# Reordered prologue loads, PE and DVE prologue steps, and FFN operand sums in the hybrid conv/S5 block

A Trainium2 kernel in raw Bass, reviewed for correctness before it was run.

## The reference

~~~python
import math
import jax, jax.numpy as jnp
from jax import lax
import numpy as np
D_MODEL = 1024
BATCH = 1
SEQ = 2048
DEPTH = 1
CONV_WIDTH = D_MODEL // 2
CONV_KERNEL = 31
SSM_WIDTH = D_MODEL // 2
SSM_GROUP = 16
SSM_GROUPS = SSM_WIDTH // SSM_GROUP
SSM_STATE = 64
FFN_HIDDEN = ((8 * D_MODEL + 3 * 256 - 1) // (3 * 256)) * 256
IN_COLS = 2 * CONV_WIDTH + SSM_WIDTH + 2 * D_MODEL
N_MOD = 6
EPS = 1e-6
DT_MIN = 1e-3
DT_MAX = 1e-1
kernel_name = "hybrid_conv_s5_gated_block"
def rmsnorm(x, g):
    x32 = x.astype(jnp.float32)
    y = x32 * lax.rsqrt(jnp.mean(x32 * x32, axis=-1, keepdims=True) + EPS)
    return (y * g.astype(jnp.float32)).astype(x.dtype)
def layernorm(x, g, b):
    x32 = x.astype(jnp.float32)
    mu = jnp.mean(x32, axis=-1, keepdims=True)
    var = jnp.mean(jnp.square(x32 - mu), axis=-1, keepdims=True)
    y = (x32 - mu) * lax.rsqrt(var + EPS)
    return (y * g.astype(jnp.float32) + b.astype(jnp.float32)).astype(x.dtype)
def conformer_conv(u_glu, conv_w, conv_b, ln_g, ln_b, w_proj):
    a, gate = jnp.split(u_glu, 2, axis=-1)
    u = a * jax.nn.sigmoid(gate)
    y = lax.conv_general_dilated(
        u, conv_w[:, None, :].astype(u.dtype), window_strides=(1,),
        padding=[(CONV_KERNEL - 1, 0)],
        dimension_numbers=("NWC", "WIO", "NWC"),
        feature_group_count=CONV_WIDTH) + conv_b
    y = jax.nn.silu(layernorm(y, ln_g, ln_b))
    return y @ w_proj
def _scan_combine(e1, e2):
    a1r, a1i, b1r, b1i = e1
    a2r, a2i, b2r, b2i = e2
    ar = a2r * a1r - a2i * a1i
    ai = a2r * a1i + a2i * a1r
    br = a2r * b1r - a2i * b1i + b2r
    bi = a2r * b1i + a2i * b1r + b2i
    return (ar, ai, br, bi)
def s5_mixer(u, a_re, a_im, b_re, b_im, c_re, c_im, d, log_dt, w_glu):
    bsz, seq, _ = u.shape
    f32 = jnp.float32
    u32 = u.astype(f32).reshape(bsz, seq, SSM_GROUPS, SSM_GROUP)
    ar, ai = a_re.astype(f32), a_im.astype(f32)
    dt = jnp.exp(log_dt.astype(f32))[:, None]
    mag = jnp.exp(dt * ar)
    e_re, e_im = mag * jnp.cos(dt * ai), mag * jnp.sin(dt * ai)
    n_re, n_im = e_re - 1.0, e_im
    den = ar * ar + ai * ai
    q_re = (n_re * ar + n_im * ai) / den
    q_im = (n_im * ar - n_re * ai) / den
    br32, bi32 = b_re.astype(f32), b_im.astype(f32)
    bb_re = q_re[..., None] * br32 - q_im[..., None] * bi32
    bb_im = q_re[..., None] * bi32 + q_im[..., None] * br32
    bu_re = jnp.einsum("bsgh,gph->bsgp", u32, bb_re)
    bu_im = jnp.einsum("bsgh,gph->bsgp", u32, bb_im)
    abar_re = jnp.broadcast_to(e_re, bu_re.shape)
    abar_im = jnp.broadcast_to(e_im, bu_re.shape)
    _, _, x_re, x_im = lax.associative_scan(
        _scan_combine, (abar_re, abar_im, bu_re, bu_im), axis=1)
    y = (jnp.einsum("bsgp,ghp->bsgh", x_re, c_re.astype(f32))
         - jnp.einsum("bsgp,ghp->bsgh", x_im, c_im.astype(f32)))
    y = y.reshape(bsz, seq, SSM_WIDTH) + d.astype(f32) * u.astype(f32)
    y = jax.nn.gelu(y).astype(u.dtype)
    za, zb = jnp.split(y @ w_glu, 2, axis=-1)
    return za * jax.nn.sigmoid(zb)
def setup_inputs(seed: int = 0) -> dict:
    key = jax.random.key(seed)
    ks = jax.random.split(key, 32)
    f32 = jnp.float32
    L, D, G, P, H = DEPTH, D_MODEL, SSM_GROUPS, SSM_STATE, SSM_GROUP
    def nrm(k, shape, fan_in):
        return jax.random.normal(k, shape, f32) * fan_in ** -0.5
    def gain(k, shape):
        return 1.0 + 0.05 * jax.random.normal(k, shape, f32)
    n_idx = jnp.arange(P, dtype=f32)
    a_re = -0.5 + 0.01 * jax.random.normal(ks[8], (L, G, P), f32)
    a_im = math.pi * n_idx[None, None, :] + 0.01 * jax.random.normal(ks[9], (L, G, P), f32)
    log_dt = jax.random.uniform(ks[10], (L, G), f32, math.log(DT_MIN), math.log(DT_MAX))
    return {
        "x": jax.random.normal(ks[0], (BATCH, SEQ, D), f32),
        "c": jax.random.normal(ks[1], (BATCH, D), f32),
        "w_ada": nrm(ks[2], (L, D, N_MOD * D), D) * 0.5,
        "b_ada": 0.02 * jax.random.normal(ks[3], (L, N_MOD * D), f32),
        "norm1_g": gain(ks[4], (L, D)),
        "w_in": nrm(ks[5], (L, D, IN_COLS), D),
        "conv_w": nrm(ks[6], (L, CONV_KERNEL, CONV_WIDTH), CONV_KERNEL),
        "conv_b": 0.02 * jax.random.normal(ks[7], (L, CONV_WIDTH), f32),
        "conv_ln_g": gain(ks[11], (L, CONV_WIDTH)),
        "conv_ln_b": 0.02 * jax.random.normal(ks[12], (L, CONV_WIDTH), f32),
        "conv_proj": nrm(ks[13], (L, CONV_WIDTH, D), CONV_WIDTH),
        "ssm_a_re": a_re,
        "ssm_a_im": a_im,
        "ssm_b_re": nrm(ks[14], (L, G, P, H), 2 * H),
        "ssm_b_im": nrm(ks[15], (L, G, P, H), 2 * H),
        "ssm_c_re": nrm(ks[16], (L, G, H, P), P),
        "ssm_c_im": nrm(ks[17], (L, G, H, P), P),
        "ssm_d": jax.random.normal(ks[18], (L, SSM_WIDTH), f32),
        "ssm_log_dt": log_dt,
        "ssm_glu": nrm(ks[19], (L, SSM_WIDTH, 2 * D), SSM_WIDTH),
        "w_out": nrm(ks[20], (L, D, D), D),
        "norm2_g": gain(ks[21], (L, D)),
        "w_ffn_in": nrm(ks[22], (L, D, 2 * FFN_HIDDEN), D),
        "w_ffn_out": nrm(ks[23], (L, FFN_HIDDEN, D), FFN_HIDDEN),
        "final_g": gain(ks[24], (D,)),
    }
def reference(x, c, w_ada, b_ada, norm1_g, w_in, conv_w, conv_b, conv_ln_g, conv_ln_b,
              conv_proj, ssm_a_re, ssm_a_im, ssm_b_re, ssm_b_im, ssm_c_re, ssm_c_im,
              ssm_d, ssm_log_dt, ssm_glu, w_out, norm2_g, w_ffn_in, w_ffn_out, final_g):
    c_act = jax.nn.silu(c)
    split_pts = [2 * CONV_WIDTH, 2 * CONV_WIDTH + SSM_WIDTH, 2 * CONV_WIDTH + SSM_WIDTH + D_MODEL]
    for l in range(DEPTH):
        mod = (c_act @ w_ada[l] + b_ada[l])[:, None, :]
        sh1, sc1, g1, sh2, sc2, g2 = jnp.split(mod, N_MOD, axis=-1)
        h = rmsnorm(x, norm1_g[l]) * (1.0 + sc1) + sh1
        z = h @ w_in[l]
        u_conv, u_ssm, gl_conv, gl_ssm = jnp.split(z, split_pts, axis=-1)
        y_conv = conformer_conv(u_conv, conv_w[l], conv_b[l], conv_ln_g[l],
                                conv_ln_b[l], conv_proj[l])
        y_ssm = s5_mixer(u_ssm, ssm_a_re[l], ssm_a_im[l], ssm_b_re[l], ssm_b_im[l],
                         ssm_c_re[l], ssm_c_im[l], ssm_d[l], ssm_log_dt[l], ssm_glu[l])
        merged = jax.nn.sigmoid(gl_conv) * y_conv + jax.nn.sigmoid(gl_ssm) * y_ssm
        x = x + g1 * (merged @ w_out[l])
        h = rmsnorm(x, norm2_g[l]) * (1.0 + sc2) + sh2
        f_gate, f_up = jnp.split(h @ w_ffn_in[l], 2, axis=-1)
        x = x + g2 * ((jax.nn.silu(f_gate) * f_up) @ w_ffn_out[l])
    return rmsnorm(x, final_g)
_drawn_inputs = setup_inputs
def setup_inputs(seed=0):
    import zlib
    import numpy as np
    out = dict(_drawn_inputs(seed))
    spreads = {}
    factors = {'b_ada': 3.234,
     'norm1_g': 8.0,
     'conv_b': 8.0,
     'conv_ln_g': 8.0,
     'conv_ln_b': 25.82,
     'ssm_a_re': 64.0,
     'ssm_a_im': 64.0,
     'ssm_b_re': 64.0,
     'ssm_b_im': 64.0,
     'ssm_c_re': 64.0,
     'ssm_c_im': 64.0,
     'ssm_log_dt': 64.0,
     'norm2_g': 3.82}
    for name, (base, spread) in spreads.items():
        noise = np.random.default_rng([zlib.crc32(name.encode()), seed]).standard_normal(out[name].shape)
        drawn = base * np.exp(spread * noise) if base else spread * noise
        out[name] = __import__('jax').numpy.asarray(drawn.astype(out[name].dtype))
    for name, factor in factors.items():
        out[name] = (out[name] * factor).astype(out[name].dtype)
    return out
~~~

## The kernel before

This version passed the check below.

Parts that the change does not touch are left out, as marked.

~~~python
from contextlib import ExitStack
import numpy as np
import concourse.bass as bass
from concourse import mybir
ALU = mybir.AluOpType
ACT = mybir.ActivationFunctionType
F32 = mybir.dt.float32
F32R = mybir.dt.float32r
BF16 = mybir.dt.bfloat16
I32 = mybir.dt.int32
P = 128
EPS = 1e-6
class Steps:
    def __init__(self, sem, stages):
        self.sem, self.at, self.names, self.next = sem, {}, dict(stages), {}
        total = 0
        for stage, names in stages:
            self.next[stage] = 0
            for name in names:
                total += 1
                assert (stage, name) not in self.at, name
                self.at[stage, name] = total
# ... lines 23 to 32 left out
def build(nc, x, c, w_ada, b_ada, norm1_g, w_in, conv_w, conv_b, conv_ln_g, conv_ln_b, conv_proj,
          ssm_a_re, ssm_a_im, ssm_b_re, ssm_b_im, ssm_c_re, ssm_c_im, ssm_d, ssm_log_dt, ssm_glu,
          w_out, norm2_g, w_ffn_in, w_ffn_out, final_g, out):
    SEQ, D = x.shape[1], x.shape[2]
    TAPS, CW = conv_w.shape[1], conv_w.shape[2]
    G, NST, HG = ssm_b_re.shape[1:]
    FF = w_ffn_out.shape[1]
    SW = G * HG
    TB = 512
    NB = SEQ // TB
    TT = TB // P
    KD = D // P
    KC = CW // P
    KS = SW // P
    KF = FF // P
    T = P // HG
    NC = TB // T
    GQ = 512 // NC
    NQ = G // GQ
    GT = P // HG
    HALO = TAPS - 1
    CH = 1024
    HALF = D // 2
    ADA = 8
    SLABS = [(k, h, r) for h in range(2) for r in range(2) for k in range(2)]
    RAW, SPL = 3, 2
    SSM = 4
# ... lines 60 to 64 left out
    FIRST_CHUNKS = [[("us", pair_, half) for half in range(2) for pair_ in range(KS // 2)] + sum(conv_chunks, [])]
    FIRST_CHUNKS += [conv_chunks[0] + ssm_chunks[0:2] + conv_chunks[1] + ssm_chunks[2:4] + conv_chunks[2]
                     + conv_chunks[3]] * (NB - 1)
    WEIGHT_CHUNKS = [("in", o_gl + i * P) for i in range(2 * KD)]
# ... lines 69 to 72 left out
    WEIGHT_CHUNKS = [first + WEIGHT_CHUNKS for first in FIRST_CHUNKS]
    NW = len(WEIGHT_CHUNKS[0])
    NA = KD + 1
    PIECES = [("mul", 0, 0), ("mul", 0, 1)]
    for k in range(1, NA):
        PIECES += [(op, k, half) for op in ("mul", "add") for half in range(2)]
    PIECE_AT = []
# ... lines 80 to 90 left out
    NG = SEQ // (2 * TB)
    NPAIR = KF
    PRODUCTS = ["B11", "T1", "T2", "B21", "T3", "B22", "T4"]
    WEIGHTS = ["A11", "S1", "S2", "A12", "S3", "S4", "A22"]
    N1 = NG * NPAIR
    KH = KD // 2
    ROWS_FROM = 12
    T_FROM = 2
    OUT = ["M1", "M7", "M2", "M6", "M5", "M3", "M4"]
    KH2 = KF // 2
    NP = 7 * NG
    N2 = NP * KH2
    OW, HR = 4, 7
    TAIL = 3
    QUARTER = {"M1": "a", "M7": "c", "M2": "b", "M6": "c", "M5": "a", "M3": "b", "M4": "d"}
    SUMMED = ["M7", "M6", "M5", "M3"]
    TSUMS = ["T1", "T3", "T2", "T4"]
    B_OF = {"M1": (0, 0), "M2": (1, 0), "M3": (1, 1), "M7": "T3", "M6": "T2", "M5": "T1", "M4": "T4"}
    K_PARTS = [(k, min(k + 3, KF // 2)) for k in range(0, KF // 2, 3)]
    OUT_BANKS = [[7, 0, 2, 4], [1, 3, 5, 6]]
    assert NB == 2 * NG and NPAIR % 2 == 0
    x2_d = nc.dram_tensor("x2_scratch", (SEQ, D), F32).ap()
    hid_d = nc.dram_tensor("hid_scratch", (FF, SEQ), F32).ap()
    tsum_d = nc.dram_tensor("tsum_scratch", (KH2 * P, 4, HALF), F32).ap()
    us_d = nc.dram_tensor("us_scratch", (SW, T, NC), F32).ap()
    ys_d = nc.dram_tensor("ys_scratch", (SW, T, NC), F32).ap()
    wt_d = nc.dram_tensor("wt_scratch", (P, G, P), F32).ap()
    vk_d = nc.dram_tensor("vk_scratch", (P, G, 2, P), F32).ap()
# ... lines 119 to 126 left out
    with ExitStack() as ctx:
# ... lines 128 to 269 left out
        bank = [ctx.enter_context(nc.psum_tensor(f"bank{i}", [P, 512], F32)) for i in range(8)]
        Z, Q = [0, 1, 2, 3], [4, 5, 6, 7]
        def sem(name):
            return ctx.enter_context(nc.semaphore(name))
        R = range
# ... lines 275 to 279 left out
        GY, GE = [9] + [8] * (NB - 1), [13] * NB
        pair = lambda p: (2 * p, 2 * p + 1)
        gl = lambda lo, hi: [f"gl{i}" for i in R(lo, hi)]
        TURN = [[0, 1, 2], [3, 4, 5], [6, 7], []]
        MADE = ["g1", "sh2", "sc2", "g2"]
# ... lines 285 to 299 left out
            for p in R(KD // 2):
                ln, zb = [["ln1"], ["ln2"], [], []][p], [f"zb{m}" for m in pair(p)]
                names += [f"za{m}" for m in pair(p)] + (ln + zb if b else zb + ln)
            names += ad(b) + [f"cp{m}" for m in R(KD)]
            for f in R(2):
                for j in R(KD // 2):
                    names += [f"oc{f}{j}"] if j < KD // 2 - 1 else [f"o{f}{i}" for i in R(TT)]
                    names += [f"h{k}" for k in TURN[j]] if f == 0 else []
            return names
        pe_pro = ["vc", "ada1", "v1", "v0", "ada3", "sums0", "h0", "h1", "mt0", "h2", "h3", "A0", "ada5", "bx", "sums1", "A1",
                  "mt1", "h4", "h5", "h6", "h7", "v2"]
        pe_mix = [pe_steps(b) for b in R(NB)]
        tensor = Steps(sem("tensor_done"), [("pro", pe_pro)] + list(enumerate(pe_mix)))
        def act_steps(b):
            if b == 0:
                names = [f"us{m}" for m in R(KS)] + ["ug0"] + [f"wt{n}" for n in R(8)] + ["mk", "kr", "kt", "ug1", "ug2"]
                names += [f"kk{n}" for n in R(8)] + ["ka", "sk", "ck", "ug3"] + [f"S{q}" for q in R(NQ)]
            else:
                names = ["ug0", "us0", "us1", "ug1", "us2", "us3", "ug2"] + [f"S{q}" for q in R(NQ)] + ["ug3"]
            names += gl(0, GY[b])
# ... lines 320 to 333 left out
        CONV = [[tiles_01[:20], tiles_01[20:26], tiles_01[26:] + tiles_23[:-14], tiles_23[-14:]]]
# ... lines 335 to 364 left out
        FIXED = {"ln1": 6, "ln2": 7, "za2": 5, "za3": 6, "za6": 7, "za7": 6, "ad0": 4, "ad1": 5}
# ... lines 366 to 434 left out
        ENDS = [(0, 2), (2, TT)]
# ... lines 436 to 439 left out
        ORDER = [["T1", "T2", "T3", "B22", "T4"], PRODUCTS]
        SUMS = ["T1", "T2", "T3", "B22", "T4"]
# ... lines 442 to 488 left out
        SECOND = {3: [0, 1], 5: [2, 3], 7: [4, 5, 6, 7]}
        block = ctx.enter_context(nc.Block())
        @block.vector
        def _(dve):
            v = nc.vector
            def link(ins, name=None):
                mark["n"] = mark.get("n", 0) + 1
                ins.then_inc(pro_v, 1)
                dve.wait_ge(pro_v, mark["n"])
                if name:
                    mark[name] = mark["n"]
            dve.wait_ge(consts, 7)
            TWO_PI = 2 * np.pi
            c1_ = float(np.float32(6.28125))
            c2_ = float(np.float32(TWO_PI - 6.28125))
            MAGIC = float(1.5 * 2 ** 23)
            PI_ = float(np.float32(3.1415925))
# ... lines 506 to 522 left out
            def low(lo, src, hi, stage, step):
                v.tensor_tensor(lo, src, hi.bitcast(F32), ALU.subtract).then_inc(*vec.step(stage, step))
            def norm_mean(stage):
                dve.wait_ge(*scal.after(stage, "ns3"))
                v.tensor_scalar(ss[:], ss[:], 1.0 / D, EPS, ALU.mult, ALU.add).then_inc(*vec.step(stage, "nms"))
            def norm_root(stage):
                dve.wait_ge(*scal.after(stage, "nsd"))
                v.reciprocal(rs[:], sd[:]).then_inc(*vec.step(stage, "nr"))
# ... lines 531 to 549 left out
            def slab_step(n, j):
# ... lines 551 to 558 left out
                else:
                    link(v.scalar_tensor_tensor(out=sums, in0=ada[n % ADA][:, j, :], scalar=cact[:, k:k + 1],
                                                in1=sums, op0=ALU.mult, op1=ALU.add),
                         f"slab{n}" if j == KD // 2 - 1 else None)
            def slab_sum(n):
                for j in R(KD // 2):
                    slab_step(n, j)
            def modulation_half(half):
                dve.wait_ge(*tensor.after("pro", f"sums{half}"))
                link(v.tensor_copy(modrow[half][:], mod_bank[half][0:2, :]), f"modrow{half}")
                dve.wait_ge(*tensor.after("pro", f"mt{half}"))
# ... lines 570 to 575 left out
            slab_sum(0)
            dve.wait_ge(*tensor.after("pro", "v1"))
            for cols in (slice(0, 6 * KD), slice(7 * KD, nv_rows)):
                link(v.tensor_copy(vt[:, cols], bank[7][:, cols]), "vt")
            dve.wait_ge(*tensor.after("pro", "v0"))
            link(v.tensor_copy(sv[:, 0:2, :].rearrange("p a g -> p (a g)"), bank[3][:, 0:2 * G]), "poles")
            ar, ai, dt, th, lg, ph, t0, t1 = (sv[:, n, :] for n in R(8))
            qr, qi, nr, den = (sv[:, n, :] for n in R(8, 12))
            dve.wait_ge(*scal.after("pro", "dt"))
            link(v.tensor_tensor(lg, dt, ar, ALU.mult))
            link(v.tensor_tensor(th, dt, ai, ALU.mult))
            reduce_angle(th, th, t0)
            slab_sum(2)
            norm_mean("pro")
            link(v.tensor_tensor(t0, ar, ar, ALU.mult))
            link(v.tensor_tensor(t1, ai, ai, ALU.mult))
            link(v.tensor_tensor(den, t0, t1, ALU.add))
            link(v.reciprocal(den, den))
            norm_root("pro")
            link(v.tensor_tensor(jexp[:], iota_f[:, 0:T + 1].unsqueeze(2).broadcast_to([P, T + 1, G]),
                                 lg.unsqueeze(1).broadcast_to([P, T + 1, G]), ALU.mult))
            angles(jarg[:, 0, :, :], jarg[:, 1, :, :], jtmp[:], th, T + 1, "jargs")
            modulation_half(0)
            for k in R(KH):
                h_split("pro", k)
                slab_step(4, k)
            slab_sum(6)
            slab_sum(7)
            flat2 = lambda a: a[:].rearrange("p a b -> p (a b)")
            dve.wait_ge(*scal.after("pro", "cj"))
            link(v.tensor_tensor(jer[:], jexp[:], jer[:], ALU.mult))
# ... lines 607 to 626 left out
            first, second, part = grouped(4), grouped(5), grouped(6)
            dve.wait_ge(*tensor.after("pro", "bx"))
            link(v.tensor_tensor(b1[:], first, by_h(qr), ALU.mult))
            link(v.tensor_tensor(ptmp[:], first, by_h(qi), ALU.mult))
# ... lines 631 to 637 left out
            for s in R(T):
# ... lines 639 to 644 left out
                link(v.tensor_tensor(wm[:, :, s, :], wm[:, :, s, :], part, ALU.add))
            dve.wait_ge(*tensor.after("pro", "v2"))
            link(v.tensor_copy(cwt[:].rearrange("p m t -> p (m t)"), bank[7][:, 0:KC * TAPS]), "cwt")
            link(v.tensor_scalar(ph, th, float(T), None, ALU.mult))
# ... lines 649 to 684 left out
            gated(0, 2)
            def x_sum(g, name):
                a, op, b_ = {"T1": ("B12", ALU.subtract, "B11"), "T2": ("X22", ALU.subtract, "T1"),
                             "T3": ("T2", ALU.subtract, "B11"), "B22": ("T2", ALU.add, "T1"),
# ... lines 689 to 696 left out
                if name == "T2":
                    dve.wait_ge(xsum_done, xsum_count(g, "T1"))
                if name == "T3":
                    dve.wait_ge(xsum_done, xsum_count(g, "T2"))
                    if g == 0:
                        wait_self(NB - 1, f"hl{KH - 1}")
                if name == "B22":
                    dve.wait_ge(xlo_done, xcount(g, "T1"))
                if name == "T4":
                    dve.wait_ge(xlo_done, xcount(g, "B21")) if g else wait_self(NB - 1, f"hl{KD - 1}")
# ... lines 707 to 711 left out
            def mixers(b, last=False):
# ... lines 713 to 806 left out
                def channel_sum(dst, src, name):
                    sums = bank[4][:]
                    v.tensor_tensor(sums, src[:, 0, :], src[:, 1, :], ALU.add).then_inc(*vec.step(b, f"{name}1"))
                    wait_self(b, f"{name}1")
                    v.tensor_tensor(sums, sums, src[:, 2, :], ALU.add).then_inc(*vec.step(b, f"{name}2"))
                    wait_self(b, f"{name}2")
                    v.tensor_tensor(dst, sums, src[:, 3, :], ALU.add).then_inc(*vec.step(b, f"{name}3"))
                wait_self(b, f"c{TAPS - 1}_{KC - 1}")
                channel_sum(dt_[2][:], yc, "s1")
                if b == 0:
# ... lines 817 to 821 left out
                gated_ssm(*R(0 if b else 1, 2))
                dve.wait_ge(*scal.after(b, f"sq{KC - 1}"))
                channel_sum(dt_[3][:], sq, "s2")
                dve.wait_ge(*scal.after(b, "ns3"))
# ... lines 826 to 889 left out
            last_residual = mixers(NB - 1, last=True)
            def sum_of(q, n, dst, product_, other, i):
                dve.wait_ge(product_done, 7 * q + i + 1)
                if n:
                    dve.wait_ge(sum_done, 7 * q + n)
                v.tensor_tensor(dst[:], product_[:], other[:], ALU.add).then_inc(sum_done, 1)
            def hidden(q, c):
                dve.wait_ge(gate_done, 2 * q + 1 + c)
                dve.wait_ge(sum_done, 7 * q + (7, 5)[c])
# ... lines 899 to 926 left out
            x_low(0, "T4")
            for q in R(N1):
                g, n = divmod(q, NPAIR)
                rp, part = divmod(n - ROWS_FROM, 2)
                norm = g < NG - 1 and 0 <= rp < 4
                sums = g < NG - 1 and n == NPAIR - 2
                ending = g < NG - 1 and n == NPAIR - 1
                if ending:
                    x_low(g + 1, "B11")
                dve.wait_ge(copy_done, q + 1)
                sum_of(q, 0, fsum2, bank[2], fcopy, 2)
                sum_of(q, 1, fsum4, bank[1], fsum2, 2)
                t_sums = g == NG - 1 and T_FROM <= n < T_FROM + KH2
                if t_sums:
                    t_sum(n - T_FROM, "T1")
                    t_sum(n - T_FROM, "T3")
                if norm and part == 0:
                    dve.wait_ge(rows_act, 3 * rp + 2)
                    v.tensor_scalar(ss2[:, 0:2], ss2[:, 0:2], 1.0 / D, EPS, ALU.mult, ALU.add).then_inc(rows_dve, 1)
                if ending:
                    x_low(g + 1, "T1")
                sum_of(q, 2, bank[3], bank[3], fcopy, 3)
                if sums:
                    x_sum(g + 1, "T1")
                if ending:
                    x_low(g + 1, "T2")
                sum_of(q, 3, fsum2, bank[4], fsum2, 4)
                sum_of(q, 4, bank[1], bank[1], fsum2, 4)
                if q == N1 - 1:
                    hid_low(0)
                    hid_low(1)
                if t_sums:
                    t_sum(n - T_FROM, "T2")
                if sums:
                    x_sum(g + 1, "T2")
                if ending:
                    x_low(g + 1, "B21")
                sum_of(q, 5, bank[5], bank[5], fsum4, 5)
                hidden(q, 1)
                if ending:
                    x_low(g + 1, "T3")
                sum_of(q, 6, bank[6], bank[6], fsum2, 6)
                hidden(q, 0)
                if sums:
                    x_sum(g + 1, "T3")
                if t_sums:
                    t_sum(n - T_FROM, "T4")
                if norm and part == 0:
                    dve.wait_ge(rows_act, 3 * rp + 3)
                    v.reciprocal(rs2[:, 0:2], sd2[:, 0:2]).then_inc(rows_dve, 1)
                    dve.wait_ge(rows_dve, 4 * rp + 2)
                    for i in R(2):
                        v.tensor_scalar(row_pair[:, i, :], row_pair[:, i, :], rs2[:, i:i + 1], None, ALU.mult)\
                            .then_inc(rows_dve, 1)
                if ending:
                    x_sum(g + 1, "B22")
                    x_sum(g + 1, "T4")
                    x_low(g + 1, "B22")
                    x_low(g + 1, "T4")
            def hid_sum(n):
                p, k = divmod(n, KH2)
                g, name = p // 7, OUT[p % 7]
                if name not in SUMMED:
                    return
                a, b_, c_, d_ = (quarter[x][:, k, :] for x in "abcd")
# ... lines 992 to 1043 left out
            def gate_u3(g, i):
# ... lines 1045 to 1047 left out
                dve.wait_ge(*outs.after(g, f"U3 gated{i}"))
                v.tensor_tensor(row, row, ws, ALU.add).then_inc(*outs.step(g, f"U3 rows{i}"))
            def final_over(g, half):
                blk = 2 * g + half
# ... lines 1052 to 1062 left out
            def end_rows(n):
# ... lines 1064 to 1072 left out
                for i in R(lo_, hi_):
                    row = x3[1][i][:, 0:HALF]
                    v.scalar_tensor_tensor(out=row, in0=row, scalar=rs[:, i:i + 1], in1=fgb[:, 0:HALF],
                                           op0=ALU.mult, op1=ALU.mult).then_inc(*end_dve.step(n, f"row{i}"))
            for n in R(N2):
                p, k = divmod(n, KH2)
# ... lines 1079 to 1098 left out
                    combine(NP - 1, i)
                end_rows(n)
        @block.scalar
        def _(act):
            s = nc.scalar
            def load_xs(src, row, tiles=R(TT)):
                for i in tiles:
                    act.dma_start(xs[:, i, :], src[bass.ds(row + i * P, P), :]).then_inc(xs_in, 16)
            act.dma_start(nat_c[:], c[0].rearrange("(k p) -> k p", p=P)).then_inc(c_in, 16)
            act.dma_start(sv[:, 2, :], ssm_log_dt[0].partition_broadcast(P)).then_inc(log_dt_in, 16)
            load_xs(x_d, 0)
            for n, (row, src) in enumerate(((6 * KD, c[0]), (0, b_ada[0]), (7 * KD, norm1_g[0]), (8 * KD, norm2_g[0]),
                                            (9 * KD, conv_b[0]), (9 * KD + KC, conv_ln_g[0]),
                                            (9 * KD + 2 * KC, conv_ln_b[0]))):
                k = src.shape[0] // P
                act.dma_start(nat_v[row:row + k, :], src.rearrange("(k p) -> k p", p=P)).then_inc(vectors_in, 16)
            def norm_stats(stage, n_loads):
                act.wait_ge(xs_in, n_loads)
                for i in R(TT):
                    if i:
                        act.wait_ge(*scal.after(stage, f"ns{i - 1}"))
                    s.activation(junk[:], xs[:, i, :], ACT.Square, accum_out=ss[:, i:i + 1])\
                        .then_inc(*scal.step(stage, f"ns{i}"))
                act.wait_ge(*vec.after(stage, "nms"))
                s.activation(sd[:], ss[:], ACT.Sqrt).then_inc(*scal.step(stage, "nsd"))
# ... lines 1124 to 1129 left out
                h_staged(stage[kh][0][:, j, :], turned, k).then_inc(*scal.step(b, f"hh{k}"))
                h_staged(xc_hi[("B11", "B21")[kh]][:, j, :], turned, k).then_inc(*scal.step(b, f"h{k}"))
            def h_tile(stage, k, which):
                act.wait_ge(*tensor.after(stage, f"h{k}"))
                turned = bank[plan[stage, f"h{k}"]][:]
                for dst, step in ((h_hi[:, k, :], f"hh{k}"), (turned, f"h{k}")):
                    s.activation(dst, turned, ACT.Identity, scale=scale[which][:, k:k + 1],
                                 bias=mod[:, 2 * which * KD + k:2 * which * KD + k + 1])\
                        .then_inc(*scal.step(stage, step))
            for n, src in enumerate((ssm_a_re[0], ssm_a_im[0])):
                for half in R(2):
                    act.dma_start(nat_a[n * G:(n + 1) * G, half * NST:(half + 1) * NST], src).then_inc(poles_in, 16)
            for n in R(2):
                for a in R(2):
                    act.dma_start(nat_b[n][:, a, :, :], (ssm_b_re, ssm_b_im)[(n + a) % 2][0]).then_inc(bx_in, 16)
            act.wait_ge(consts, 7)
            act.wait_ge(x2_out[1], 1)
            s.activation(sd[:, 0:1], half_pi[:], ACT.Silu).then_inc(*scal.step("pro", "pre"))
            act.wait_ge(*tensor.after("pro", "vc"))
            act.wait_ge(*scal.after("pro", "pre"))
            s.activation(cact, bank[6][:, 0:KD], ACT.Silu).then_inc(*scal.step("pro", "cs"))
            act.wait_ge(log_dt_in, 16)
            s.activation(sv[:, 2, :], sv[:, 2, :], ACT.Exp).then_inc(*scal.step("pro", "dt"))
            norm_stats("pro", 64)
            act.wait_ge(*vec.after("pro", "nr"))
            for i in R(TT):
                s.activation(xs[:, i, :], xs[:, i, :], ACT.Copy, scale=rs[:, i:i + 1]).then_inc(*scal.step("pro", f"nx{i}"))
            act.wait_ge(pro_v, mark["scale00"])
            for k in R(KH):
                h_tile("pro", k, 0)
            act.wait_ge(pro_v, mark["jargs"])
            s.activation(jexp[:], jexp[:], ACT.Exp).then_inc(*scal.step("pro", "ej"))
            s.activation(mag_t[:], sv[:, 4, :], ACT.Exp, scale=float(T)).then_inc(*scal.step("pro", "m8"))
            s.activation(jei[:], jarg[:, 0, :, :], ACT.Sin).then_inc(*scal.step("pro", "sj"))
            s.activation(jer[:], jarg[:, 1, :, :], ACT.Sin, bias=half_pi[:, 0:1]).then_inc(*scal.step("pro", "cj"))
            act.wait_ge(pro_v, mark["scale01"])
            for k in R(KH, KD):
                h_tile("pro", k, 0)
# ... lines 1168 to 1174 left out
            def angle_turns():
                act.wait_ge(*scal.after("pro", "m8"))
                s.activation(mag_k[:, :, 1:], mag_t[:].unsqueeze(2).broadcast_to([P, G, NC]), ACT.Copy)\
                    .then_inc(*scal.step(0, "mk"))
                act.wait_ge(pro_v, mark["angles"])
                act.wait_ge(turns_set, 2)
                s.activation(ktmp[:], sin_t[:], ACT.Identity, scale=float(1 / (2 * np.pi)), bias=turns[:, 0:1])\
# ... lines 1182 to 1184 left out
            def rotation_tables():
                act.wait_ge(pro_v, mark["kargs"])
                s.activation(cos_t[:], sin_t[:], ACT.Abs).then_inc(*scal.step(0, "ka"))
                act.wait_ge(*scal.after(0, "ka"))
                s.activation(sin_t[:], sin_t[:], ACT.Sin, scale=nsign[:, 0:1]).then_inc(*scal.step(0, "sk"))
                s.activation(cos_t[:], cos_t[:], ACT.Sin, scale=-1.0, bias=half_pi[:, 0:1]).then_inc(*scal.step(0, "ck"))
            def kernel_tiles():
                act.wait_ge(pro_v, mark["vm"])
                act.dma_start(vk_d[:, :, 0, :], vm[:, :, 1:, :].rearrange("p g s h -> p g (s h)")).then_inc(mat_out, 16)
                act.wait_ge(wt_out, 16)
# ... lines 1195 to 1199 left out
            def store_kernel(*steps):
                act.wait_ge(pro_v, mark["kst"])
                act.wait_ge(zeros_in, 16)
                for t in steps:
                    act.dma_start(vk_d[t * HG:(t + 1) * HG, :, 1, t * HG:],
                                  kst[:, :, 0:T - t, :].rearrange("p g s h -> p g (s h)")).then_inc(mat_out, 16)
            def exchange(dst, src, landed):
                for to, half in ((0, 1), (1, 0)):
# ... lines 1208 to 1210 left out
                    act.dma_start(d, s_).then_inc(landed, 16)
            def x_high(g, name):
                if name in SUMS:
                    act.wait_ge(xsum_done, xsum_count(g, name))
# ... lines 1215 to 1219 left out
            def out_high(w):
                act.wait_ge(raw_in[w % RAW], 16 * ((NB - 1) * (NW // RAW) + w // RAW + 1))
                act.wait_ge(*chunk_used[NB - 1][w - SPL])
                s.activation(w_hi[w % SPL][:], raw[w % RAW][:], ACT.Copy).then_inc(out_hi_done, 1)
            def mixers(b, next_x, row, which, last=False):
                def ssm_input(m):
                    act.wait_ge(*tensor.after(b, f"us{m}"))
# ... lines 1227 to 1413 left out
                for f in R(1 if last else 2):
# ... lines 1415 to 1420 left out
                    if f == 0:
                        for i in R(TT):
                            act.wait_ge(x2_out[i], 1 + 16 * (2 * b + 1))
                            act.dma_start(xr[i][:], x_d[bass.ds(b * TB + i * P, P), HALF:]).then_inc(xr_in[i], 16)
            def w_high(q, i):
                name = WEIGHTS[i]
# ... lines 1427 to 1485 left out
            for q in R(N1):
# ... lines 1487 to 1521 left out
                    stage_rows(rp, 1)
                if ending:
                    x_high(g + 1, "B21")
                ahead(4)
                if norm and part == 1:
                    stage_rows(rp, 2)
                if ending:
                    x_high(g + 1, "T3")
                gate_silu(q, 1)
                ahead(5)
                if norm and part == 0:
                    act.wait_ge(rows_dve, 4 * rp + 1)
                    s.activation(sd2[:, 0:2], ss2[:, 0:2], ACT.Sqrt).then_inc(rows_act, 1)
                if norm and part == 1:
                    stage_rows(rp, 3)
                ahead(6)
                if ending:
                    x_high(g + 1, "B22")
                    x_high(g + 1, "T4")
            def copy_m1(p, i):
                g = p // 7
                act.wait_ge(out_done, tile_done(p, i))
                if g:
                    act.wait_ge(*outs.after(g - 1, f"C12 sum{i}"))
                s.activation(vsum[:, i, :], bank[OUT_BANKS[p % 2][i]][:], ACT.Copy).then_inc(v_copied, 1)
            def load_x3(g, half, tiles=R(TT)):
                for i in tiles:
                    row = (2 * g + half) * TB + i * P
                    act.dma_start(x3[half][i][:], x2_d[row:row + P, :]).then_inc(x3_in[half], 16)
            def final_stat(g, half, i):
                blk = 2 * g + half
# ... lines 1553 to 1639 left out
        def _(pe):
# ... lines 1641 to 1646 left out
            def modulation_rows(n):
# ... lines 1648 to 1653 left out
                ins.then_inc(*tensor.step("pro", f"ada{n}"))
            def modulation_sums(half, parts):
                for kind, slab, part in parts:
                    pe.wait_ge(pro_v, mark[slab])
                    ins = t.matmul(mod_bank[half][0:2, :], one_row[:, 3 - kind:5 - kind],
                                   acc[:, part * HALF:(part + 1) * HALF], start=False, stop=slab == parts[-1][1])
                ins.then_inc(*tensor.step("pro", f"sums{half}"))
            def modulation_turn(half):
                pe.wait_ge(pro_v, mark[f"modrow{half}"])
                for j in R(4):
                    ins = t.transpose(mod_bank[half][:, 2 * j:2 * j + 2], modrow[half][:, j * P:(j + 1) * P],
                                      ident[0:2, 0:2])
                ins.then_inc(*tensor.step("pro", f"mt{half}"))
            pe.wait_ge(c_in, 16)
            t.transpose(bank[6][:, 0:KD], nat_c[:], ident[0:KD, 0:KD]).then_inc(*tensor.step("pro", "vc"))
            pe.wait_ge(pro_v, mark["zc"])
            modulation_rows(1)
            pe.wait_ge(vectors_in, 7 * 16)
            turn_rows_in(1, nat_v, bank[7])
            pe.wait_ge(poles_in, 64)
            turn_rows_in(0, nat_a, bank[3])
            modulation_rows(3)
# ... lines 1676 to 1692 left out
            def ssm_products(pair_, k):
# ... lines 1694 to 1701 left out
                return ins
            def parameter_rows():
                pe.wait_ge(bx_in, 64)
                pe.wait_ge(*vec.after("pro", "hl3"))
                for n in R(2):
                    turned = bank[4 + n][:].rearrange("p (g h) -> p g h", h=HG)
                    for h in R(HG):
                        ins = t.transpose(turned[:, :, h], nat_b[n][:, :, :, h].rearrange("g a p -> g (a p)"),
                                          ident[0:G, 0:G])
                ins.then_inc(*tensor.step("pro", "bx"))
            transposes("pro", 0)
            transposes("pro", 1)
            modulation_turn(0)
            pe.wait_ge(*scal.after("pro", "cs"))
            transposes("pro", 2)
            pe.wait_ge(split_done, RAW + 1)
            for k in R(KH):
                if k == 1:
                    transposes("pro", 3)
                ins = ssm_products(0, k)
            ins.then_inc(*tensor.step("pro", "A0"))
            pe.wait_ge(pro_v, mark["vt"])
            modulation_rows(5)
            parameter_rows()
            pe.wait_ge(pro_v, mark["scale00"])
            pe.wait_ge(pro_v, mark["poles"])
            pe.wait_ge(split_done, RAW + 2)
            ssm_products(1, 0)
            ssm_products(1, 1)
            modulation_sums(1, [(0, "slab6", 1), (1, "slab7", 0)])
            ssm_products(1, 2)
            ssm_products(1, 3).then_inc(*tensor.step("pro", "A1"))
            modulation_turn(1)
            transposes("pro", 4)
            pe.wait_ge(pro_v, mark["scale01"])
            transposes("pro", 5)
            def ssm_rest():
                pe.wait_ge(split_done, RAW + 3)
                for k in R(KH, KD):
                    if k == KD - 1:
                        pe.wait_ge(taps_in, 16 * KC)
                        pe.wait_ge(*vec.after("pro", "hl7"))
                        turn_rows_in(2, nat_w, bank[7])
                    ssm_products(0, k)
                    if k < KH + 2:
# ... lines 1747 to 1750 left out
            def state_matrix():
                pe.wait_ge(pro_v, mark["cwt"])
                pe.wait_ge(cx_in, 64)
                for n in R(2):
# ... lines 1755 to 1763 left out
            def kernel_tiles():
                pe.wait_ge(pro_v, mark["vm"])
                for n in R(8):
                    wait_bank(0, f"kk{n}")
# ... lines 1768 to 2003 left out
        def _(pool):
# ... lines 2005 to 2024 left out
            pool.wait_ge(consts, 5)
            g.memset(sign[0:NST, :], -1.0).then_inc(cleared, 1)
            pool.wait_ge(ones_set, 1)
            g.memset(one_row[:, 3:4], 1.0).then_inc(ones_set, 1)
            g.memset(nsign[0:NST, :], 1.0).then_inc(consts, 1)
            g.tensor_copy(iota_f[:], iota_i[:]).then_inc(consts, 1)
            g.memset(part128[:], 1.0 / P).then_inc(cleared, 1)
            pool.wait_ge(*scal.after("pro", "cs"))
            pool.wait_ge(cleared, 3)
            def scale_part(part, k, half):
# ... lines 2035 to 2037 left out
                if k == 0 and half == 0:
                    pool.wait_ge(*(tensor.after(part - 1, ad(part - 1)[-1]) if part else tensor.after("pro", "mt1")))
                g.tensor_tensor((ada_part if k else acc)[:, cols], ada_part[:, cols], factor, ALU.mult)\
                    .then_inc(part_scaled, 1)
# ... lines 2042 to 2105 left out
                g.tensor_tensor(ow_lo[n % OW][:], fraw[n % 4][:, 0:HALF], ow_hi[n % OW][:].bitcast(F32), ALU.subtract)\
                    .then_inc(ow_lo_done, 1)
        @block.sync
        def _(sp):
            def load_slab(n):
                kind, half, rows = SLABS[n]
                col = kind * D + half * HALF
                sp.dma_start(ada[n % ADA][:], ada_d[:, rows * KD // 2:(rows + 1) * KD // 2, col:col + HALF])\
                    .then_inc(ada_in[n % ADA], 16)
            for n in R(4):
                load_slab(n)
            def load_small():
                for m in R(KC):
                    sp.dma_start(nat_w[m * TAPS:(m + 1) * TAPS, :], conv_w[0][:, m * P:(m + 1) * P])\
                        .then_inc(taps_in, 16)
                for n, (re, im) in enumerate(((ssm_c_re, ssm_c_im), (ssm_c_im, ssm_c_re))):
                    flat = lambda a: a[0].rearrange("g h p -> (g h) p").rearrange("(t q) p -> q t p", q=P)
                    sp.dma_start(cx[:, n, :, 0:NST], flat(re)).then_inc(cx_in, 16)
                    sp.dma_start(cx[:, n, :, NST:], flat(im)).then_inc(cx_in, 16)
                with nc.allow_non_contiguous_dma(reason="the skip's diagonal, 512 values"):
                    sp.dma_start(dvec[:], ssm_d[0].rearrange("(g h) -> h g", h=HG)).then_inc(dvec_in, 16)
# ... lines 2127 to 2163 left out
            for b in R(NB):
                ssm_user = [f"S{q}" for q in R(NQ)] + [f"Y{q}" for q in R(NQ) for _ in R(2)]
                def load_ssm(n):
# ... lines 2167 to 2172 left out
                    else:
                        sp.wait_ge(wt_out, 16)
                        sp.wait_ge(pro_v, mark["kargs"])
                        sp.wait_ge(*tensor.after(0, "ct1"))
                    if b == 0 and n == NQ:
# ... lines 2178 to 2186 left out
                    ahead = {12: [0, 1, 2, 3], 20: [4, 5], 21: [6, 7], 24: [8, 9], 25: [10, 11]}
                for n, key in enumerate(WEIGHT_CHUNKS[b]):
                    for m in ahead.get(n, []):
                        load_ssm(m)
                    for part, k, half in part_loads.get(NW * b + n, []):
                        load_part(part, k, half)
                    if b == 0 and n == 2:
                        for slab in R(4, 8):
                            load_slab(slab)
                    load(b, n, key)
                    if b == 0 and n == 3:
                        load_small()
            def load_pair(q):
                for up in R(2):
                    r = 2 * (q % 2) + up
                    if q >= 2:
                        sp.wait_ge(wlo_done, 7 * (q - 1))
                    elif r < RAW:
                        sp.wait_ge(split_done, NB * NW + r + 1)
# ... lines 2206 to 2216 left out
            def load_rows(rp):
# ... lines 2218 to 2222 left out
                for i in R(2):
                    row = 2 * TB + (2 * rp + i) * P
                    sp.dma_start(row_pair[:, i, :], x2_d[row:row + P, :]).then_inc(rows_in, 16)
            def load_wsrc(k):
                if k:
                    sp.wait_ge(tsum_done, 5 * k)
                else:
                    sp.wait_ge(xlo_done, xcount(NG - 1, "T3"))
                for i in R(2):
                    row = (k + i * KH2) * P
                    sp.dma_start(row_pair[:, i, :], w_ffn_out[0][row:row + P, :]).then_inc(wsrc_in, 16)
            def store_tsums(k):
                sp.wait_ge(tsum_done, 5 * (k + 1))
# ... lines 2236 to 2308 left out
            for n, (lo_, hi_) in enumerate(ENDS):
                for i in R(lo_, hi_):
                    sp.wait_ge(*end_dve.after(n, f"row{i}"))
                    sp.dma_start(out_d[SEQ - TB + i * P:SEQ - TB + (i + 1) * P, 0:HALF], x3[1][i][:, 0:HALF])\
                        .then_inc(rows_out[1], 16)
        for s_ in (tensor, scal, vec, outs, end_act, end_dve):
            s_.finished()
INPUTS = ["x", "c", "w_ada", "b_ada", "norm1_g", "w_in", "conv_w", "conv_b", "conv_ln_g", "conv_ln_b",
          "conv_proj", "ssm_a_re", "ssm_a_im", "ssm_b_re", "ssm_b_im", "ssm_c_re", "ssm_c_im",
          "ssm_d", "ssm_log_dt", "ssm_glu", "w_out", "norm2_g", "w_ffn_in", "w_ffn_out", "final_g"]
def kernel(**inputs):
# ... lines 2320 to 2323 left out
    for name in INPUTS:
        a = np.ascontiguousarray(inputs[name])
        arrays[f"in_{name}"] = a
        args.append(nc.dram_tensor(f"in_{name}", a.shape, mybir.dt.from_np(a.dtype), kind="ExternalInput").ap())
    shape = inputs["x"].shape
    args.append(nc.dram_tensor("out_0", shape, F32, kind="ExternalOutput").ap())
# ... lines 2330 to 2333 left out
~~~

## The change

The change shortens the prologue and evens out the work at the FFN group boundary. Input loads are shared between the ACT and SP queues, so the first x tiles arrive sooner and the SSM B parameters, needed later, queue behind the modulation slabs. PE turns h4 and h5 and finishes the second modulation half before the B-parameter transposes, and DVE runs the norm statistics ahead of slab 2. In the FFN loop, the next group's operand sums and low parts move to places where DVE and ACT have room.

~~~diff
--- before.py
+++ after.py
@@ -305,10 +305,10 @@
                 for j in R(KD // 2):
                     names += [f"oc{f}{j}"] if j < KD // 2 - 1 else [f"o{f}{i}" for i in R(TT)]
                     names += [f"h{k}" for k in TURN[j]] if f == 0 else []
             return names
-        pe_pro = ["vc", "ada1", "v1", "v0", "ada3", "sums0", "h0", "h1", "mt0", "h2", "h3", "A0", "ada5", "bx", "sums1", "A1",
-                  "mt1", "h4", "h5", "h6", "h7", "v2"]
+        pe_pro = ["vc", "ada1", "v1", "v0", "ada3", "sums0", "h0", "h1", "mt0", "h2", "h3", "A0", "ada5", "h4", "sums1",
+                  "mt1", "h5", "bx", "A1", "h6", "h7", "v2"]
         pe_mix = [pe_steps(b) for b in R(NB)]
         tensor = Steps(sem("tensor_done"), [("pro", pe_pro)] + list(enumerate(pe_mix)))
         def act_steps(b):
             if b == 0:
@@ -584,17 +584,17 @@
             dve.wait_ge(*scal.after("pro", "dt"))
             link(v.tensor_tensor(lg, dt, ar, ALU.mult))
             link(v.tensor_tensor(th, dt, ai, ALU.mult))
             reduce_angle(th, th, t0)
-            slab_sum(2)
-            norm_mean("pro")
             link(v.tensor_tensor(t0, ar, ar, ALU.mult))
             link(v.tensor_tensor(t1, ai, ai, ALU.mult))
             link(v.tensor_tensor(den, t0, t1, ALU.add))
             link(v.reciprocal(den, den))
-            norm_root("pro")
+            norm_mean("pro")
             link(v.tensor_tensor(jexp[:], iota_f[:, 0:T + 1].unsqueeze(2).broadcast_to([P, T + 1, G]),
                                  lg.unsqueeze(1).broadcast_to([P, T + 1, G]), ALU.mult))
+            norm_root("pro")
+            slab_sum(2)
             angles(jarg[:, 0, :, :], jarg[:, 1, :, :], jtmp[:], th, T + 1, "jargs")
             modulation_half(0)
             for k in R(KH):
                 h_split("pro", k)
@@ -932,8 +932,12 @@
                 sums = g < NG - 1 and n == NPAIR - 2
                 ending = g < NG - 1 and n == NPAIR - 1
                 if ending:
                     x_low(g + 1, "B11")
+                if sums:
+                    x_sum(g + 1, "T1")
+                    x_sum(g + 1, "T2")
+                    x_sum(g + 1, "T3")
                 dve.wait_ge(copy_done, q + 1)
                 sum_of(q, 0, fsum2, bank[2], fcopy, 2)
                 sum_of(q, 1, fsum4, bank[1], fsum2, 2)
                 t_sums = g == NG - 1 and T_FROM <= n < T_FROM + KH2
@@ -945,10 +949,8 @@
                     v.tensor_scalar(ss2[:, 0:2], ss2[:, 0:2], 1.0 / D, EPS, ALU.mult, ALU.add).then_inc(rows_dve, 1)
                 if ending:
                     x_low(g + 1, "T1")
                 sum_of(q, 2, bank[3], bank[3], fcopy, 3)
-                if sums:
-                    x_sum(g + 1, "T1")
                 if ending:
                     x_low(g + 1, "T2")
                 sum_of(q, 3, fsum2, bank[4], fsum2, 4)
                 sum_of(q, 4, bank[1], bank[1], fsum2, 4)
@@ -956,20 +958,17 @@
                     hid_low(0)
                     hid_low(1)
                 if t_sums:
                     t_sum(n - T_FROM, "T2")
-                if sums:
-                    x_sum(g + 1, "T2")
+                sum_of(q, 5, bank[5], bank[5], fsum4, 5)
+                if ending:
+                    x_sum(g + 1, "B22")
+                hidden(q, 1)
+                sum_of(q, 6, bank[6], bank[6], fsum2, 6)
+                hidden(q, 0)
                 if ending:
                     x_low(g + 1, "B21")
-                sum_of(q, 5, bank[5], bank[5], fsum4, 5)
-                hidden(q, 1)
-                if ending:
                     x_low(g + 1, "T3")
-                sum_of(q, 6, bank[6], bank[6], fsum2, 6)
-                hidden(q, 0)
-                if sums:
-                    x_sum(g + 1, "T3")
                 if t_sums:
                     t_sum(n - T_FROM, "T4")
                 if norm and part == 0:
                     dve.wait_ge(rows_act, 3 * rp + 3)
@@ -978,9 +977,8 @@
                     for i in R(2):
                         v.tensor_scalar(row_pair[:, i, :], row_pair[:, i, :], rs2[:, i:i + 1], None, ALU.mult)\
                             .then_inc(rows_dve, 1)
                 if ending:
-                    x_sum(g + 1, "B22")
                     x_sum(g + 1, "T4")
                     x_low(g + 1, "B22")
                     x_low(g + 1, "T4")
             def hid_sum(n):
@@ -1104,15 +1102,10 @@
             def load_xs(src, row, tiles=R(TT)):
                 for i in tiles:
                     act.dma_start(xs[:, i, :], src[bass.ds(row + i * P, P), :]).then_inc(xs_in, 16)
             act.dma_start(nat_c[:], c[0].rearrange("(k p) -> k p", p=P)).then_inc(c_in, 16)
+            load_xs(x_d, 0, R(2))
             act.dma_start(sv[:, 2, :], ssm_log_dt[0].partition_broadcast(P)).then_inc(log_dt_in, 16)
-            load_xs(x_d, 0)
-            for n, (row, src) in enumerate(((6 * KD, c[0]), (0, b_ada[0]), (7 * KD, norm1_g[0]), (8 * KD, norm2_g[0]),
-                                            (9 * KD, conv_b[0]), (9 * KD + KC, conv_ln_g[0]),
-                                            (9 * KD + 2 * KC, conv_ln_b[0]))):
-                k = src.shape[0] // P
-                act.dma_start(nat_v[row:row + k, :], src.rearrange("(k p) -> k p", p=P)).then_inc(vectors_in, 16)
             def norm_stats(stage, n_loads):
                 act.wait_ge(xs_in, n_loads)
                 for i in R(TT):
                     if i:
@@ -1135,14 +1128,8 @@
                 for dst, step in ((h_hi[:, k, :], f"hh{k}"), (turned, f"h{k}")):
                     s.activation(dst, turned, ACT.Identity, scale=scale[which][:, k:k + 1],
                                  bias=mod[:, 2 * which * KD + k:2 * which * KD + k + 1])\
                         .then_inc(*scal.step(stage, step))
-            for n, src in enumerate((ssm_a_re[0], ssm_a_im[0])):
-                for half in R(2):
-                    act.dma_start(nat_a[n * G:(n + 1) * G, half * NST:(half + 1) * NST], src).then_inc(poles_in, 16)
-            for n in R(2):
-                for a in R(2):
-                    act.dma_start(nat_b[n][:, a, :, :], (ssm_b_re, ssm_b_im)[(n + a) % 2][0]).then_inc(bx_in, 16)
             act.wait_ge(consts, 7)
             act.wait_ge(x2_out[1], 1)
             s.activation(sd[:, 0:1], half_pi[:], ACT.Silu).then_inc(*scal.step("pro", "pre"))
             act.wait_ge(*tensor.after("pro", "vc"))
@@ -1527,17 +1514,18 @@
                     stage_rows(rp, 2)
                 if ending:
                     x_high(g + 1, "T3")
                 gate_silu(q, 1)
+                if ending:
+                    x_high(g + 1, "B22")
                 ahead(5)
                 if norm and part == 0:
                     act.wait_ge(rows_dve, 4 * rp + 1)
                     s.activation(sd2[:, 0:2], ss2[:, 0:2], ACT.Sqrt).then_inc(rows_act, 1)
                 if norm and part == 1:
                     stage_rows(rp, 3)
                 ahead(6)
                 if ending:
-                    x_high(g + 1, "B22")
                     x_high(g + 1, "T4")
             def copy_m1(p, i):
                 g = p // 7
                 act.wait_ge(out_done, tile_done(p, i))
@@ -1714,28 +1702,27 @@
             modulation_turn(0)
             pe.wait_ge(*scal.after("pro", "cs"))
             transposes("pro", 2)
             pe.wait_ge(split_done, RAW + 1)
+            transposes("pro", 3)
             for k in R(KH):
-                if k == 1:
-                    transposes("pro", 3)
                 ins = ssm_products(0, k)
             ins.then_inc(*tensor.step("pro", "A0"))
             pe.wait_ge(pro_v, mark["vt"])
             modulation_rows(5)
-            parameter_rows()
             pe.wait_ge(pro_v, mark["scale00"])
             pe.wait_ge(pro_v, mark["poles"])
+            transposes("pro", 4)
+            modulation_sums(1, [(0, "slab6", 1), (1, "slab7", 0)])
             pe.wait_ge(split_done, RAW + 2)
             ssm_products(1, 0)
+            modulation_turn(1)
             ssm_products(1, 1)
-            modulation_sums(1, [(0, "slab6", 1), (1, "slab7", 0)])
+            pe.wait_ge(pro_v, mark["scale01"])
+            transposes("pro", 5)
+            parameter_rows()
             ssm_products(1, 2)
             ssm_products(1, 3).then_inc(*tensor.step("pro", "A1"))
-            modulation_turn(1)
-            transposes("pro", 4)
-            pe.wait_ge(pro_v, mark["scale01"])
-            transposes("pro", 5)
             def ssm_rest():
                 pe.wait_ge(split_done, RAW + 3)
                 for k in R(KH, KD):
                     if k == KD - 1:
@@ -2111,10 +2098,22 @@
                 kind, half, rows = SLABS[n]
                 col = kind * D + half * HALF
                 sp.dma_start(ada[n % ADA][:], ada_d[:, rows * KD // 2:(rows + 1) * KD // 2, col:col + HALF])\
                     .then_inc(ada_in[n % ADA], 16)
-            for n in R(4):
-                load_slab(n)
+            load_slab(0)
+            for i in R(2, TT):
+                sp.dma_start(xs[:, i, :], x_d[i * P:(i + 1) * P, :]).then_inc(xs_in, 16)
+            load_slab(1)
+            for n, (row, src) in enumerate(((6 * KD, c[0]), (0, b_ada[0]), (7 * KD, norm1_g[0]), (8 * KD, norm2_g[0]),
+                                            (9 * KD, conv_b[0]), (9 * KD + KC, conv_ln_g[0]),
+                                            (9 * KD + 2 * KC, conv_ln_b[0]))):
+                k = src.shape[0] // P
+                sp.dma_start(nat_v[row:row + k, :], src.rearrange("(k p) -> k p", p=P)).then_inc(vectors_in, 16)
+            for n, src in enumerate((ssm_a_re[0], ssm_a_im[0])):
+                for half in R(2):
+                    sp.dma_start(nat_a[n * G:(n + 1) * G, half * NST:(half + 1) * NST], src).then_inc(poles_in, 16)
+            load_slab(2)
+            load_slab(3)
             def load_small():
                 for m in R(KC):
                     sp.dma_start(nat_w[m * TAPS:(m + 1) * TAPS, :], conv_w[0][:, m * P:(m + 1) * P])\
                         .then_inc(taps_in, 16)
@@ -2192,8 +2191,11 @@
                         load_part(part, k, half)
                     if b == 0 and n == 2:
                         for slab in R(4, 8):
                             load_slab(slab)
+                        for n in R(2):
+                            for a in R(2):
+                                sp.dma_start(nat_b[n][:, a, :, :], (ssm_b_re, ssm_b_im)[(n + a) % 2][0]).then_inc(bx_in, 16)
                     load(b, n, key)
                     if b == 0 and n == 3:
                         load_small()
             def load_pair(q):
~~~

## The check

The check is the build for the chip, then a run in the instruction-level simulator with its race detector on. The run must end, and the outputs must be finite and agree with the reference within bounds. The ways it can end:

A. it passes
B. a data race: two accesses to the same memory (SBUF, PSUM or DRAM) that nothing orders, a PSUM bank conflict among them
C. a semaphore race: a wait that different increments can meet, or an increment or clear that is not ordered with a wait and can change what the wait sees
D. deadlock or hang: instructions wait on each other for ever, whether the build finds the cycle, the simulator stops, or the run times out
E. NaN or inf turns up in an output or on the way
F. wrong values: finite, but they differ from the reference by more than the check allows
G. a read of memory that was never written or still holds another tile's data, or an access out of bounds
H. the build refuses the kernel: no space, an operand or instruction that the hardware rules do not allow, or a check of the builder such as low-precision accumulation
I. the chip stops the program with an error

## The review, before the run

**Least trusted: the weight-chunk loop on SP.** The loop is `for n, key in enumerate(WEIGHT_CHUNKS[b]):`. Inside its `if b == 0 and n == 2:` block, the existing slab loop uses its own name, `slab`. The new nat_b loads are written `for n in R(2):` / `for a in R(2):`. These are plain Python statements in the same function, so `n` is 1 when they finish. The next statement is `load(b, n, key)`, which therefore runs as `load(0, 1, key)` with chunk 2's key.

The body of `load` is not shown, but other lines fix its slots. `out_high` waits on `raw_in[w % RAW]` for `(NB - 1) * (NW // RAW) + w // RAW + 1` fills of 16 and reads `raw[w % RAW]`, with RAW = 3. Chunk w = 1 belongs in raw[1] and chunk w = 2 in raw[2].

SP now issues:
- n=0: raw[0], raw_in[0] to 16.
- n=1: raw[1], raw_in[1] to 16.
- n=2: slabs 4–7, four nat_b loads, then raw[1] again, raw_in[1] to 32. raw[2] gets nothing.

**Ordering of the two raw[1] writes.** Any release wait inside `load` is computed for w = 1, and the first call has already passed it. Nothing makes SP wait for the first DMA's raw_in[1]. About eight other DMA issues separate the two, well inside one DMA's latency. The Trainium skill's DMA page says that sharing a queue does not order two DMAs' writes; only the completion semaphore does. This is an unordered write-after-write. The split of chunk 1 also reads raw[1] while the second DMA may be writing it.

**Semaphore view.** The split's wait for 16 on raw_in[1] can be met by a mixture of the two DMAs' increments.

**If neither race stops the run.** The split of chunk 2 waits for raw_in[2] ≥ 16. The next load into raw[2] is w = 5, which needs chunk 2's split first. PE then stays at `pe.wait_ge(split_done, RAW + 3)`, so the run hangs. It cannot finish correctly. The question is which report comes first, and the overlapping write happens within the first microseconds.

**Other places checked**
- PE step order: the code emits h2, h3, A0, ada5, h4, sums1, mt1, h5, bx, A1, then h6, h7, v2. This matches the new `pe_pro`.
- `parameter_rows` writes banks 4 and 5 after `hl3` only, and h4 and h5 are now turned before it. That is safe if the hidden plan keeps h4 and h5 off those banks. The `scale01` wait before h5 suggests h5 uses the second modulation bank.
- PE now waits for `scale01` before bx, so DVE must produce `scale01` before its bx wait. Those lines are hidden, which leaves a secondary hang risk.
- xs_in: two DMAs from ACT and two from SP total 64, and `norm_stats("pro", 64)` waits for all. vectors_in still totals 112, poles_in 64 and bx_in 64.
- DVE: `norm_mean` and `norm_root` keep their relative order, and slab 2 still precedes `modulation_half(0)`.
- x_sum order is still T1, T2, T3, B22, T4. x_low order is still B11, T1, T2, B21, T3, B22, T4. B22's wait on x_low T1 and T4's wait on x_low B21 remain behind their producers.
- ACT's earlier `x_high(g + 1, "B22")` follows a DVE sum that is now also earlier. It comes after `gate_silu(q, 1)`, so no cycle shows.
- slabs 4–7 use separate ada slots (ADA = 8). The nat_b loads had no guard before and need none now.
- No arithmetic or dtype changes.

Chances: A 3%, B 52%, C 16%, D 24%, E 1%, F 1%, G 1%, H 1%, I 1%.

Forecast: B

## The result

The version failed with a data race.

~~~text
RaceCondition: Single-core race (core 0)
WRITE(raw1_50) without proper synchronization with prior op WRITE(raw1_50) that updates raw_in1 to 16, but this WRITE only waited on raw_in1 >= 0. Both are SDMA packets (numbered per (queue, engine) ring, over the whole run, in the order their producers registered them): prior is packets on HWDGE queue of SP (qSPDynamicHW) engines 0,1,2,3,4,5,6,7,8,9,10,11,12,13,14,15 (#18 on engine 0); current is packets on HWDGE queue of SP (qSPDynamicHW) engines 0,1,2,3,4,5,6,7,8,9,10,11,12,13,14,15 (#27 on engine 0): same ring (engine 0), but no packet from #18 up to (not including) #27 carries DMB or WB,  [cut]
Prior Instruction I-24286 :  SP DMACopy wait:S[split_done]>=2 out=[dt.float32@raw1_50_set:[[1024, 128], [256, 4], [1, 256]]] in=[dt.float32@in_w_in_set+1280:[[3584, 128], [458752, 4], [1, 256]]] queue=qSPDynamicHW mode=Copy oob_is_err=True cce_op=AluOpType.bypass single_packet=False ant_dge_precooked=True  update:S[raw_in1]+=16
Current Instruction I-24296 :  SP DMACopy wait:S[split_done]>=2 out=[dt.float32@raw1_50_set:[[1024, 128], [256, 4], [1, 256]]] in=[dt.float32@in_w_in_set+1836032:[[3584, 128], [458752, 4], [1, 256]]] queue=qSPDynamicHW mode=Copy oob_is_err=True cce_op=AluOpType.bypass single_packet=False ant_dge_precooked=True  update:S[raw_in1]+=16
~~~

## The repair

A later version passed the same check. Against the failing version:

~~~diff
--- before.py
+++ after.py
@@ -2186,21 +2186,21 @@
                     ahead = {12: [0, 1, 2, 3], 20: [4, 5], 21: [6, 7], 24: [8, 9], 25: [10, 11]}
                 for n, key in enumerate(WEIGHT_CHUNKS[b]):
                     for m in ahead.get(n, []):
                         load_ssm(m)
                     for part, k, half in part_loads.get(NW * b + n, []):
                         load_part(part, k, half)
                     if b == 0 and n == 2:
                         for slab in R(4, 8):
                             load_slab(slab)
-                        for n in R(2):
+                        for i in R(2):
                             for a in R(2):
-                                sp.dma_start(nat_b[n][:, a, :, :], (ssm_b_re, ssm_b_im)[(n + a) % 2][0]).then_inc(bx_in, 16)
+                                sp.dma_start(nat_b[i][:, a, :, :], (ssm_b_re, ssm_b_im)[(i + a) % 2][0]).then_inc(bx_in, 16)
                     load(b, n, key)
                     if b == 0 and n == 3:
                         load_small()
             def load_pair(q):
                 for up in R(2):
                     r = 2 * (q % 2) + up
                     if q >= 2:
                         sp.wait_ge(wlo_done, 7 * (q - 1))
                     elif r < RAW:
~~~

## Why

**The fault.** The new nat_b loads sit in the body of `for n, key in enumerate(WEIGHT_CHUNKS[b]):` and reuse its variable: `for n in R(2):` / `for a in R(2):`. When this inner loop ends, `n` is 1. The next line, `load(b, n, key)`, then runs as `load(0, 1, key)` on the trip whose chunk number is 2. `key` is still chunk 2's key. The slab loop just above uses `slab` and does no harm.

**What the message confirms.**
- The source addresses. The first entries of `FIRST_CHUNKS[0]` run over pairs inside halves, and `w_in` has 3584 columns. With the S5 columns starting at 1024, chunk 1 is pair 1, half 0, so its offset is 1024 + 256 = 1280. That is the prior instruction's `in_w_in_set+1280`. Chunk 2 is pair 0, half 1: 512 × 3584 + 1024 = 1836032, the current instruction's offset. So chunk 2's weights go into `raw1`, which belongs to chunk 1, and not into raw[2].
- The guard. Both instructions carry `wait:S[split_done]>=2`. PE waits for `split_done, RAW + 1`, `RAW + 2` and `RAW + 3` for the first three chunks. A load guard of w + 1 fits those numbers, so chunk 2 should have waited for 3. The value 2 is chunk 1's guard, already passed by the first load, and it holds nothing back.
- The distance. From the opening loads SP issues slab 0, two x tiles, slab 1, seven vectors, four pole loads, slab 2 and slab 3, which is 17 DMAs. Counted from 0, chunk 0 is #17 and chunk 1 is #18. Four slabs and four nat_b loads take #19 to #26. The second write of `raw1` is #27, as the tool prints.

The first load raises raw_in1 from 0 to 16. SP never waits for that 16 before it issues the second write, hence `only waited on raw_in1 >= 0`. Both writes are on the SP queue, and the tool finds no ordering packet between #18 and #27.

**The repair.** Only the loop variable is renamed, from `n` to `i`. The line that cures is `for i in R(2):`; the two uses in the DMA line, `nat_b[i]` and `(i + a) % 2`, follow from it. `load` again gets n = 2, so the buffer, the guard and the semaphore all return to chunk 2's own. This removes the misplaced load itself. It does not merely add an order between two writes that should never have shared a buffer.

No other line changes. The reordered PE steps, the DVE moves, the loads shared between the queues and the FFN sums all remain in the repaired version, which passes. That closes the review's secondary worries about banks 4 and 5 and about `scale01` before bx.

**Not settled.** The body of `load` and the splits of these chunks are left out, and the message is cut. No run shows what would follow if the race did not stop the simulation. A hang on raw[2], which receives no chunk 2, follows from the slot arithmetic if the split waits on `raw_in` as `out_high` does, but is not run.

## On a chip

Very probably harmful, though not run on a chip: chunk 2 never reaches raw[2], so a split that waits on its own `raw_in` slot, as `out_high` does with `raw_in[w % RAW]`, would wait for ever. The overlap of the two writes is the lesser harm, yet the Trainium skill's "DMA: Bandwidth & Descriptors" says that DMAs on one queue are not ordered in their writes without a wait on the completion semaphore. The hang rests on the code's slot arithmetic; the body of `load` is not shown.

## The review in hindsight

The review was right, in cause and in letter. The deciding step was to follow Python's scoping through the loop: "`n` is 1 when they finish", so the call "runs as `load(0, 1, key)` with chunk 2's key". It then noted that the guard computed for w = 1 had already been passed, which the two equal `split_done` waits in the message bear out.

One supporting remark bears on issue times alone, not on when the transfers run: that the eight issues between the writes lie "well inside one DMA's latency". Four of those are slabs of 128 × 4 × 512 fp32 values, 1 MiB each, queued on the same ring between the two writes, so in time the first write may well finish before the second starts. The verdict did not need that remark, because the missing wait is enough for a race detector.

## What to carry to other kernels

When code is moved into the body of an existing Python loop, check every loop variable it brings against the names still read later in that body; an inner `for` overwrites the outer name for the rest of the trip. In an unrolled kernel such a name usually selects buffer, guard and semaphore together, so one wrong value issues a consistent load into the wrong slot. Two DMA writes to the same bytes need something that orders the second after the first one's completion, such as a wait on the first one's completion semaphore; being on the same queue is not enough. Matching the tool's source offsets to the chunk numbers shows which trip issued an instruction, and matching its wait value shows which index that trip used.
